# A change to a kernel

A Trainium2 kernel in raw Bass. Each change is traced through the code before it is run; then its result is given, and at the end why.

## The inputs

From the reference program:

~~~python
D_MODEL = 1024
BATCH = 1
SEQ = 256
DEPTH = 2
D_MIX = D_MODEL
GROUP_W = D_MIX // 4
HEAD_DIM = 64
GLA_HEADS = GROUP_W // HEAD_DIM
GLA_GATE_RANK = 16
GLA_GATE_NORMALIZER = 16.0
GLA_CHUNK = 64
FOX_HEADS = GROUP_W // HEAD_DIM
FOX_BLOCK = 128
SSM_HEADS = GROUP_W // HEAD_DIM
SSM_HEAD_DIM = HEAD_DIM
SSM_GROUPS = 2
SSM_STATE = 128
SSM_CONV = 4
SSM_CHUNK = 128
SSM_XBC = GROUP_W + 2 * SSM_GROUPS * SSM_STATE
SC_GROUPS = 4
SC_CONV = 3
D_FF = 2816
EPS = 1e-6
GLA_COLS = 4 * GROUP_W + GLA_GATE_RANK
FOX_COLS = 3 * GROUP_W + FOX_HEADS
SSM_COLS = GROUP_W + SSM_XBC + SSM_HEADS
SC_COLS = 3 * GROUP_W
IN_COLS = GLA_COLS + FOX_COLS + SSM_COLS + SC_COLS
NSA_HEADS = 8
NSA_KV_HEADS = 2
NSA_GROUP = NSA_HEADS // NSA_KV_HEADS
MOBA_HEADS = 8
MIX_WIDTH = (NSA_HEADS + MOBA_HEADS) * HEAD_DIM
ROT_DIM = HEAD_DIM // 4
ROPE_THETA = 500000.0
CMP_LEN = 32
CMP_STRIDE = 16
CMP_HIDDEN = 256
SLC_BLOCK = 64
SLC_TOPN = 16
WINDOW = 512
MOBA_BLOCK = 256
MOBA_TOPK = 3
def setup_inputs(seed=0):
    out = dict(first_inputs(seed))
    for name, value in second_inputs(seed + 1).items():
        if name != "x":
            out[name + "_2"] = value
    return out
def setup_inputs(seed=0):
    import zlib
    import numpy as np
    out = dict(_drawn_inputs(seed))
    spreads = {}
    factors = {'ffn1_norm': 3.231,
     'gla_b_gate': 3.86,
     'gla_norm': 8.0,
     'fox_b_forget': 2.673,
     'fox_q_norm': 6.02,
     'fox_k_norm': 7.46,
     'fox_out_norm': 4.628,
     'ssm_conv_b': 3.214,
     'ssm_norm': 4.972,
     'sc_out_norm': 5.037,
     'ffn2_norm': 5.89,
     'norm_ffn1_2': 8.0,
     'norm_mix_2': 8.0,
     'pos_ck_2': 8.0,
     'pos_cv_2': 18.985,
     'norm_ffn2_2': 8.0,
     'norm_final_2': 7.847}
    for name, (base, spread) in spreads.items():
        noise = np.random.default_rng([zlib.crc32(name.encode()), seed]).standard_normal(out[name].shape)
        drawn = base * np.exp(spread * noise) if base else spread * noise
        out[name] = jnp.asarray(drawn.astype(out[name].dtype))
    for name, factor in factors.items():
        out[name] = (out[name] * factor).astype(out[name].dtype)
    return out
~~~

## The kernel

This version passes the check below. Parts that the changes do not touch are left out, as marked.

~~~python
from contextlib import ExitStack
import numpy as np
import concourse.bass as bass
from concourse import mybir
F32 = mybir.dt.float32
F32R = mybir.dt.float32r
I32 = mybir.dt.int32
ALU = mybir.AluOpType
ACT = mybir.ActivationFunctionType
AX = mybir.AxisListType.X
P = 128
SEQ, D, FF, DEPTH = 256, 1024, 2816, 2
NT = SEQ // P
KD = D // P
GW, HD, H = 256, 64, 4
# ... lines 16 to 34 left out
NCMP = 15
NCT = 16
# ... lines 37 to 40 left out
def slot1(c):
    assert c != NO_SLOT
# ... lines 43 to 49 stand in the diff
          27: (("gla_kv", 7),), 29: (("gla_o", 1),), 30: (("gla_sums", 2),), 31: (("gla_r", 2), ("sc_sums", 3)), 32: (("sc_r", 3),)}
BRANCHES = ("ssd", "fox", "gla", "sc")
GAIN_AT = {"gla": 0, "fox": 2, "ssd": 4, "sc": 6}
KSW, Q0, KVC, GATES, VSW, Q1, M0, MV0, M1, M2, M3, CK, MV1, CV = range(14)
FIRST = {KSW: 0, Q0: 2, KVC: 4, GATES: 6, VSW: 7, Q1: 9, M0: 11, MV0: 13, M1: 15, M2: 17, M3: 19, CK: 21, MV1: 25, CV: 27}
# ... lines 55 to 83 left out
    at, out = 0, {}
# ... lines 85 to 95 left out
        self.of, self.count, self.fulls = {}, [0] * 8, [0] * 8
    def add(self, name, bank, by_slot=None, times=1):
# ... lines 98 to 108 left out
    for T in range(NT):
        for half in range(2):
# ... lines 111 to 113 left out
    for T in range(NT):
        for half in range(2):
# ... lines 116 to 133 left out
        for name, bank in AFTER1.get(c, ()):
# ... lines 135 to 159 left out
        for at, name, bank in ((HID0_TURNED, ("hidT", 0), 7), (KC_DONE, "kc", 7), (CMP_SCORED, "cmp_st", 7), (CMP_BACK, "cmp_s", 2),
                               (CMP_TURNED, "cmp_pt", 2), (HID1_TURNED, ("hidT", 1), 1), (VC_DONE, "vc", 0),
                               (CMP_WEIGHED, ("cmp_o", 0), 2), (CMP_WEIGHED, ("cmp_o", 1), 3)):
# ... lines 163 to 169 left out
GATED = GW + 24
# ... lines 171 to 178 left out
        self.deep = l + blk * DEPTH
        self.each = self.deep + 1
# ... lines 181 to 201 left out
def build(nc, x_d, w_d, gain_d, last_gain_d, par1_d, par2_d, con_d, out_d):
    with ExitStack() as ctx:
        def sb(name, shape, dt=F32):
            return ctx.enter_context(nc.sbuf_tensor(name, shape, dt))
        def sem(name):
            return ctx.enter_context(nc.semaphore(name))
# ... lines 208 to 211 left out
        xs = sb("xs", [P, NT, D])
        turned = sb("turned", [P, KD, 2, SEQ], F32R)
        thi, tlo = turned[:, :, 0, :], turned[:, :, 1, :]
        gain = sb("gain", [P, 3 * KD])
        ones = sb("ones", [P, P])
        root = sb("root", [P, SEQ])
        par = sb("par", [P, max(PAR1_W, PAR2_W)])
# ... lines 219 to 227 stand in the diff
        mix = sb("mix", [P, MIX_W])
        kept = mix[:, 0:4 * SEQ].rearrange("p (s c n) -> p s c n", s=2, c=2)
        twin = [ctx.enter_context(nc.psum_tensor(f"twin{b}", [P, 1024], F32)) for b in range(4)]
        tiles = [twin[s][:].rearrange("p (c n) -> p c n", c=2) for s in range(2)]
        bank = [twin[b // 2][:, (b % 2) * 512:(b % 2 + 1) * 512] for b in range(8)]
        def c_(name):
            return con[:, CON[name][0]:CON[name][1]]
# ... lines 235 to 238 left out
        ident = c_("ident")
# ... lines 240 to 264 left out
        def m1(name, width):
            return mix[:, M1_[name]:M1_[name] + width]
        def m2(name, width):
            return mix[:, M2_[name]:M2_[name] + width]
        s_x = [sem(f"x_loaded{part}") for part in range(3)]
        s_rest = sem("rest_of_con_loaded")
# ... lines 271 to 284 left out
        act_own, dve_own = sem("act_own"), sem("dve_own")
        sm_max = sem("sm_max")
        events = {}
        def ev(name):
            if name not in events:
                events[name] = sem(name)
            return events[name]
        def wait_full(eng, L, name):
            b, _, _, by_slot = L.turns.of[name]
            if by_slot is None:
                eng.wait_ge(bank_full[b], L.fulls(name) + 1)
            else:
                eng.wait_ge(slot_used, L.slot0 + (by_slot + 1 + RING))
        def wait_drained(eng, L, name):
            b, k = L.bank(name)
            eng.wait_ge(bank_read[b], k + 2)
        def claim(pe, L, name):
            b, k = L.bank(name)
            pe.wait_ge(bank_read[b], k + 1)
            return bank[b]
# ... lines 305 to 324 left out
        def psum(L, name):
            return bank[L.bank(name)[0]]
        def full(L, name, ins):
            ins.then_inc(bank_full[L.bank(name)[0]], 1)
        def drained(L, name, ins):
            ins.then_inc(bank_read[L.bank(name)[0]], 1)
        class Own:
# ... lines 332 to 336 left out
            def wait(self):
                self.eng.wait_ge(self.done, self.n)
            def link(self, ins):
                self.step(ins)
                self.wait()
# ... lines 342 to 344 left out
        def factors_of(b):
            name, at, width = {"qk": ("rows", 0, 1024), "ssd": ("rows", 0, 512), "fox": ("rows", 512, 512),
                               "gla": ("attT", 0, 512), "sc": ("attT", 512, 512)}[b]
            return m1(name, at + width)[:, at:]
# ... lines 349 to 362 left out
        def _(sp):
# ... lines 364 to 376 left out
            def layer(l, blk):
# ... lines 378 to 380 left out
                if begun:
                    for n in range(RING):
                        load(L, n)
                        if n < 2:
                            for j in range(2 - n):
                                cols = slice(n * 512 + j * 256, 512 + n * 512 if n else 256 + j * 256)
# ... lines 387 to 425 left out
        def _(pool):
            def split_lo(L, n, i=0):
                place, _ = L.raw_use(n)
                pool.wait_ge(hi_done, L.splits(n) - RING + RING * i)
                cols = split_columns(L, n)
# ... lines 431 to 457 left out
        def _(pe):
# ... lines 459 to 580 left out
            def ffn(L, f, next_norm):
# ... lines 582 to 605 left out
                gate_up(FFN_SLOTS - 5, 1, STEPS // 2 - 1, wide=False)
# ... lines 607 to 609 left out
                    slots.append((base + n, hhi[:, c:c + SEQ], hlo[:, c:c + SEQ], made))
                if next_norm is None:
# ... lines 612 to 620 stand in the diff
                    out = claim(pe, L, ("pt", p, h))
                    wait_drained(pe, L, ("s", p, h))
                    for c in range(3):
                        mm = pe.transpose(out[:, c * P:(c + 1) * P], probs[:, h * 384 + c * P:h * 384 + (c + 1) * P], ident)
                    full(L, ("pt", p, h), mm)
# ... lines 626 to 642 left out
            def first_mixer(L):
                xbcs = m1("xbcs", 6 * SEQ).rearrange("p (t n) -> p t n", t=6)
                fT = m1("fT", 1024).rearrange("p (c t n) -> p c t n", c=2, t=2)
# ... lines 646 to 653 left out
                def gate_logits():
                    out = claim(pe, L, "gla_z")
                    pe.wait_ge(s_par, 16 * L.deep + 16)
# ... lines 657 to 660 left out
                def inputs_turned():
                    out = claim(pe, L, "xsT")
                    pe.wait_ge(ev(f"xbc_act{XBC0}"), L.one)
                    for T in range(NT):
                        for t in range(2):
                            mm = pe.transpose(out[:, T * GW + t * P:T * GW + (t + 1) * P], xbcs[:, t, T * P:(T + 1) * P], ident)
                    full(L, "xsT", mm)
                def rows_turned():
                    out = claim(pe, L, "rowsT")
                    pe.wait_ge(ev("rows_rsp"), L.one)
# ... lines 671 to 692 stand in the diff
                def state_scores(g):
                    out = claim(pe, L, f"sc{g}")
# ... lines 695 to 697 left out
                    pe.matmul(out[:, 0:SEQ], xbcs[:, 2 + g, 0:P], xbcs[:, 4 + g, :], start=True, stop=True, skip_group_check=True)
                    full(L, f"sc{g}", pe.matmul(out[:, SEQ:SEQ + P], xbcs[:, 2 + g, P:SEQ], xbcs[:, 4 + g, P:SEQ], start=True, stop=True, skip_group_check=True))
                def state_outputs():
                    out = claim(pe, L, "ssd_y")
                    for h in range(H):
                        wait = wait_drained if h % 2 == 1 else None
                        if wait:
                            wait(pe, L, f"sc{h // 2}")
                    wait_drained(pe, L, "xsT")
                    Mt, xd = m1("Mt", 1536), m1("xd", 512)
                    for t in range(2):
                        c = t * SEQ
                        for e in range(2):
                            h = 2 * t + e
                            pe.matmul(out[half_rows(e), c:c + SEQ], xd[:, h * HD:(h + 1) * HD], Mt[:, h * 384:h * 384 + SEQ], start=(t == 0), stop=False,
                                      skip_group_check=True)
                        for e in range(2):
                            h = 2 * t + e
                            mm = pe.matmul(out[half_rows(e), c + P:c + SEQ], xd[:, GW + h * HD:GW + (h + 1) * HD], Mt[:, h * 384 + SEQ:(h + 1) * 384], start=False,
                                           stop=True, skip_group_check=True)
                    full(L, "ssd_y", mm)
# ... lines 719 to 732 stand in the diff
                            rows = slice(32 * h, 32 * h + 4)
                            mm = pe.matmul(out[e][:, cols], FL[rows, T * P:(T + 1) * P], FR[rows, 0:(T + 1) * P], start=False, stop=(T == 1), skip_group_check=True)
                            if T == 1:
                                full(L, ("s", t, e), mm)
                def pair_weighted(t):
                    out = claim(pe, L, f"fox_o{t}")
                    wait_drained(pe, L, ("ip", FV))
                    for e in range(2):
                        wait_drained(pe, L, ("pt", t, e))
# ... lines 742 to 751 stand in the diff
                    full(L, f"{b}_r", spread(out, factors_of(b)))
                def keys_turned():
                    out = claim(pe, L, "gla_kd")
# ... lines 755 to 804 left out
                for c in range(2, STAGES1):
# ... lines 806 to 822 left out
                            tail(L, [(FFN_SLOTS + slot1(c) + t, sources[3][:, t, :], rests[3][:, t, :], made) for t in range(2)], wo, (L, 2))
                    if c == 9:
# ... lines 825 to 844 stand in the diff
                        state_scores(1)
                    if c == 21:
# ... lines 847 to 870 left out
            def second_mixer(L):
                kr, qr, mr = m2("kr", 512), m2("qr", 1024), m2("mr", 2048)
                vsw, mv = m2("vsw", 512), m2("mv", 1024)
# ... lines 874 to 894 left out
                def compress(c, s, n, out):
# ... lines 896 to 899 left out
                    for k in range(4):
                        step = 4 * s + k
                        at, wide = (c * NCT + step) * 2 * NCMP, 32 if step < NCT - 1 else 2 * NCMP
# ... lines 903 to 905 left out
                def pair_scores(p):
# ... lines 907 to 914 left out
                    for h in range(2):
                        rows = slice(HD * h, HD * h + HD)
                        pe.matmul(out[h][:, 0:P], q[rows, 0:P], k[rows, 0:P], start=True, stop=False, skip_group_check=True)
                    for h in range(2):
                        rows = slice(HD * h, HD * h + HD)
# ... lines 920 to 954 left out
                def compressed_scores():
# ... lines 956 to 959 left out
                    for r in range(4):
                        mm = pe.matmul(out[32 * r:32 * r + 32, 0:SEQ], m2("kc", 32), qraw[:, r * SEQ:(r + 1) * SEQ], start=True, stop=True,
                                       skip_group_check=True)
# ... lines 963 to 1044 left out
        def _(act):
            def split_hi(L, n, i=0):
# ... lines 1047 to 1049 left out
                cols = split_columns(L, n)
                nc.scalar.copy(whi[:, place, cols], raw[:, place, cols]).then_inc(hi_done, 1)
            def squares(L, w, half):
# ... lines 1053 to 1058 left out
            def upper_x(L, w, half):
                for j in (2 * half, 2 * half + 1):
                    wait_full(act, L, ("norm", w, j))
                    for c in range(2):
                        k = 2 * j + c
                        nc.scalar.activation(turned_x(w, k)[:, 0, :], psum(L, ("norm", w, j))[:, c * SEQ:(c + 1) * SEQ], ACT.Copy,
                                             scale=gain_of(L, w, k)).then_inc(thi_done, 1)
# ... lines 1066 to 1084 left out
            def normalised(L):
                root_kept(L, ("R", "mix"))
                for j in range(KD // 2):
                    act.wait_ge(ev("rescaled"), 4 * L.deep + j + 1)
                    nc.scalar.copy(thi[:, 2 * j:2 * j + 2, :], psum(L, ("norm", 1, j))[:].rearrange("p (k n) -> p k n", k=2)).then_inc(ev("upper_again"), 1)
                    if j != 2:
                        split_hi(L, FFN_SLOTS + AHEAD + 1 + min(j, 2))
            def ffn(L, f, last=False):
                base = f * (FFN_SLOTS + (MIX2 if L.blk else MIX1))
                steps0 = (2 * L.deep + f) * STEPS
                def lower_kept(s, j, up, i=0):
                    act.wait_ge(slot_used, L.slot0 + (base + up + 1 + RING) + RING * i)
                    nc.scalar.copy(kept[:, s], tiles[s][:, :, SEQ:2 * SEQ]).then_inc(lower_done, 1)
                def step(s, j, between, behind, i=0, at=None):
# ... lines 1099 to 1104 left out
                    nc.scalar.copy(hhi[:, c:c + SEQ], tiles[s][:, 1, 0:SEQ]).then_inc(hhi_done, 1)
# ... lines 1106 to 1121 left out
            def first_mixer(L, own):
# ... lines 1123 to 1131 left out
                def with_squares(name, copy, square, done, source, scale=1.0):
                    wait_full(act, L, name)
# ... lines 1134 to 1140 stand in the diff
                    for e in range(2):
                        S, pr = psum(L, ("s", t, e)), m1("P", 1536)[:, (2 * t + e) * 384:(2 * t + e + 1) * 384]
                        for T, cols in ((0, slice(0, P)), (1, slice(P, 3 * P))):
                            f = T * 4 + t * 2 + e
                            ins = nc.scalar.activation(pr[:, cols], S[:, cols], ACT.Exp, bias=m1("nm", 8)[:, f:f + 1], accum_out=m1("rowsum", 8)[:, f:f + 1])
                        drained(L, ("s", t, e), ins)
                def upper(b, i, dst):
                    act.wait_ge(ev(f"{b}_scaled"), L.one)
                    nc.scalar.copy(dst, psum(L, f"{b}_r")[:].rearrange("p (t n) -> p t n", t=2)).then_inc(thi_done, 1)
                act.wait_ge(s_par, 16 * L.deep + 16)
                normalised(L)
                for c in range(STAGES1):
# ... lines 1153 to 1169 left out
                    if c == 24:
                        wait_full(act, L, ("ip", GV))
                        nc.scalar.copy(m1("avs", 256)[0:HD, :], psum(L, ("ip", GV))[HD:2 * HD, 0:GW])
                        drained(L, ("ip", GV), nc.scalar.copy(m1("av", 512), psum(L, ("ip", GV))[:]))
                    if c == 25:
# ... lines 1175 to 1178 left out
                        drained(L, "gla_kd", nc.scalar.copy(kdT[0:HD, 2, :], kd[0:HD, GW:2 * GW]))
# ... lines 1180 to 1191 left out
                    if c == 12:
# ... lines 1193 to 1195 left out
                        nc.scalar.activation(bank[7][:, 0:SEQ], m1("rows", 6 * SEQ)[:, 2 * SEQ:3 * SEQ], ACT.Exp).then_inc(ev("rows_e"), 1)
# ... lines 1197 to 1199 left out
                        nc.scalar.activation(psum(L, "gla_z")[:], ge, ACT.Ln, bias=1.0).then_inc(ev("z_l"), 1)
                    if c == 14:
                        wait_drained(act, L, "gla_z")
                        gb = m1("gates", 1536)[:, 1024:1536]
                        nc.scalar.activation(m1("eb", 512), gb, ACT.Exp, scale=-1.0 / 16)
                        nc.scalar.activation(m1("enb", 512), gb, ACT.Exp, scale=1.0 / 16).then_inc(ev("gla_exp"), 1)
                    if c in SCORED1:
                        pair_exps(SCORED1[c])
                    if c == 23:
                        wait_drained(act, L, "ssd_y")
                        nc.scalar.activation(m1("sq", 1024)[:, 0:512], m1("Y", 1536)[:, 0:512], ACT.Square).then_inc(ev("ssd_squares"), 1)
                    if c == 30:
                        wait_drained(act, L, ("ip", DB))
                        nc.scalar.activation(m1("sq", 1024)[:, 512:1024], m1("dy", 512), ACT.Square).then_inc(ev("sc_squares"), 1)
# ... lines 1214 to 1217 left out
            def second_mixer(L, own):
# ... lines 1219 to 1222 left out
                def taken(m):
                    out = psum(L, ("ip", m))
                    wait_full(act, L, ("ip", m))
                    if m == KVC:
                        src = out[:].rearrange("p (c n) -> p c n", c=2)
                        for g in range(2):
                            nc.scalar.copy(kx[0:HD, :, g, :], src[HD * g:HD * g + HD, :, :])
                            ins = nc.scalar.copy(kx[HD:P, :, g, 0:SEQ - 1], src[HD * g:HD * g + HD, :, 1:SEQ])
                        drained(L, ("ip", m), ins)
                    elif m in (Q0, Q1):
                        act.wait_ge(ev("q_used"), L.l * 2 + (1 + (m == Q1)))
                        c = (m == Q1) * 512
# ... lines 1235 to 1242 stand in the diff
                    act.wait_ge(sm_max, DEPTH * 2 + L.l * PAIRS + (p + 1))
                    for h in range(2):
                        S = psum(L, ("s", p, h))
                        pr = probs_of(p, h)
                        for T, cols in ((0, slice(0, P)), (1, slice(P, 3 * P))):
# ... lines 1248 to 1259 left out
                def sums_kept(p):
                    wait_full(act, L, sums_of(p))
                    source = psum(L, sums_of(p))[:, 0:SEQ]
                    if p < 8:
                        drained(L, sums_of(p), nc.scalar.copy(y_sum[:, p // 2 * SEQ:(p // 2 + 1) * SEQ], source))
                    else:
                        nc.scalar.copy(early[1][:, p - 8, 0, :], source).then_inc(thi_done, 1)
                def upper(at, source):
                    nc.scalar.copy(thi[:, at:at + 2, :], source.rearrange("p (k n) -> p k n", k=2)).then_inc(ev("y_upper"), 1)
                def hidden_exp(c):
                    act.wait_ge(ev(f"gelu_in{c}"), L.one)
                    part = lambda ap: ap.rearrange("p (t n) -> p t n", n=32)[:, :, 0:2 * NCMP]
                    nc.scalar.activation(part(psum(L, ("hidT", c))[:, 128:192]), part(m2("hu", 128)[:, c * 64:c * 64 + 64]), ACT.Exp,
                                         scale=-2.0 * 0.044715 * (2.0 / np.pi) ** 0.5).then_inc(ev(f"gelu_e{c}"), 1)
                for c in range(MIX2):
# ... lines 1275 to 1281 left out
                    if c in TURNED and TURNED[c] == 9:
                        for h in range(2):
                            wait_full(act, L, ("pt", 9, h))
                            kept = m2("pt", 1536)[:, (2 + h) * 384:(3 + h) * 384]
                            drained(L, ("pt", 9, h), nc.scalar.copy(kept, psum(L, ("pt", 9, h))[:, 0:384]))
# ... lines 1287 to 1303 left out
                    if c - 1 == CMP_TURNED:
                        wait_full(act, L, "cmp_pt")
                        drained(L, "cmp_pt", nc.scalar.copy(m2("cpT", 256), psum(L, "cmp_pt")[:, 0:256]))
# ... lines 1307 to 1312 left out
            nc.scalar.dma_start(ident, con_d[:, 0:P]).then_inc(s_con, 16)
# ... lines 1314 to 1327 left out
            for T in range(NT):
                for half in range(2):
                    wait_drained(act, end, ("acc", 1, T, half))
                    h, c = slice(half * 512, half * 512 + 512), P + NT * half + T
                    nc.scalar.activation(mix[:, 4096 + 512 * (2 * T + half):4608 + 512 * (2 * T + half)], x[:, T, h], ACT.Square, scale=D ** -0.5, accum_out=stat[:, c:c + 1]).then_inc(sq_done, 1)
                    if (T, half) == (NT - 1, 0):
                        act.wait_ge(ev("last_root"), 1)
                        act.wait_ge(ev("gained"), 2)
                        nc.scalar.activation(xs[:, 0, 512:D], xs[:, 0, 512:D], ACT.Copy, scale=stat[:, 0:1]).then_inc(ev("first_ready"), 1)
            act.wait_ge(ev("last_root"), NT)
            act.wait_ge(ev("gained"), 2 * NT)
            nc.scalar.activation(xs[:, NT - 1, LEFT:D], xs[:, NT - 1, LEFT:D], ACT.Copy, scale=stat[:, NT - 1:NT]).then_inc(ev("right_ready"), 1)
# ... lines 1340 to 1342 left out
        def _(dve):
# ... lines 1344 to 1351 stand in the diff
                own.link(dve.tensor_scalar(t.bitcast(I32), v.bitcast(I32), 1, None, ALU.logical_shift_right))
                own.link(dve.tensor_scalar(out.bitcast(I32), t.bitcast(I32), -1.0, float(0x5f3759df), ALU.mult, ALU.add))
                for step in range(3):
                    own.link(dve.tensor_tensor(t, vh, out, ALU.mult))
                    own.link(dve.tensor_tensor(t, t, out, ALU.mult))
                    if step < 2:
                        own.link(dve.scalar_tensor_tensor(out, t, 1.5, out, ALU.add, ALU.mult))
                if after is None:
                    return dve.scalar_tensor_tensor(spread_out, each(t), 1.5, each(out), ALU.add, ALU.mult)
                own.link(dve.scalar_tensor_tensor(v, t, 1.5, out, ALU.add, ALU.mult))
                return dve.tensor_tensor(spread_out, each(v), each(after), ALU.mult)
            def roots(own, squares_done, ready):
# ... lines 1364 to 1370 left out
                own.wait()
# ... lines 1372 to 1381 left out
            def lower_x(L, w, half):
                for j in (2 * half, 2 * half + 1):
                    dve.wait_ge(thi_done, 28 * L.deep + ((0, 8, 20)[w] + 2 * j + 2))
                    for c in range(2):
                        k = 2 * j + c
                        xhi, xlo = (turned_x(w, k)[:, i, :] for i in range(2))
                        ins = dve.scalar_tensor_tensor(xlo, psum(L, ("norm", w, j))[:, c * SEQ:(c + 1) * SEQ], gain_of(L, w, k),
# ... lines 1389 to 1404 left out
            def normalised(L):
                wait_drained(dve, L, ("R", "mix"))
                def scaled(j):
                    out = psum(L, ("norm", 1, j))
                    for c in range(2):
                        part = out[:, c * SEQ:(c + 1) * SEQ]
                        ins = dve.scalar_tensor_tensor(part, part, gain_of(L, 1, 2 * j + c), root[:], ALU.mult, ALU.mult)
                    ins.then_inc(ev("rescaled"), 1)
                def lower(j):
                    dve.wait_ge(ev("upper_again"), 4 * L.deep + j + 1)
# ... lines 1415 to 1424 left out
            def ffn(L, f):
                base = f * (FFN_SLOTS + (MIX2 if L.blk else MIX1))
                steps0 = (2 * L.deep + f) * STEPS
                def step(s, j, up, i=0, at=None, wide=True):
                    c = s * SEQ if at is None else at
                    both, gate, h = tiles[s][:, :, 0:SEQ], kept[:, s, 0, :], tiles[s][:, 1, 0:SEQ]
                    if wide:
                        dve.wait_ge(lower_done, (2 * L.deep + f) * (STEPS - 1) + (j + 1) + 2 * i)
                        dve.tensor_tensor(both, both, kept[:, s], ALU.add).then_inc(summed, 1)
                        dve.wait_ge(summed, (2 * L.deep + f) * (STEPS - 1) + (j + 1) + 2 * i)
# ... lines 1435 to 1438 left out
                    dve.tensor_tensor(both, both, root[:].unsqueeze(1).to_broadcast([P, 2, SEQ]), ALU.mult).then_inc(rooted_done, 1)
                    dve.wait_ge(sg_done, steps0 + (j + 1) + 2 * i)
                    dve.tensor_tensor(h, gate, h, ALU.mult).then_inc(hf_done, 1)
# ... lines 1442 to 1447 left out
                    step(1, 3, 9, i)
                step(0, STEPS - 2, FFN_SLOTS - 6)
# ... lines 1450 to 1460 stand in the diff
                    for t, d in enumerate(dst):
                        w = weights[:, t * taps + k:t * taps + k + 1]
                        if back == 0:
                            ins = dve.tensor_scalar(d, src[t], w, None, ALU.mult)
                        else:
                            ins = dve.scalar_tensor_tensor(d[:, back:SEQ], src[t][:, 0:SEQ - back], w, d[:, back:SEQ], ALU.mult, ALU.add)
# ... lines 1467 to 1470 left out
                    if k:
                        own.wait()
                return ins
            def first_mixer(L, own):
# ... lines 1475 to 1481 stand in the diff
                rsp, e, w = m1("rsp", SEQ), bank[7][:, 0:SEQ], bank[7][:, SEQ:2 * SEQ]
                gnb, gna, gb = (m1("gates", 1536)[:, i * 512:(i + 1) * 512] for i in range(3))
                gq, gk, eb, enb = (m1(n, 512) for n in ("gq", "gk", "eb", "enb"))
                rl = m1("rl", 8)
                Y = {"ssd": m1("Y", 1536)[:, 0:512], "fox": m1("Y", 1536)[:, 512:1024], "gla": m1("Y", 1536)[:, 1024:1536], "sc": m1("dy", 512)}
# ... lines 1487 to 1499 left out
                    drained(L, ("ip", ROWS), dve.scalar_tensor_tensor(na, out[:, 0:SEQ], p1("rbias"), nb, ALU.add, ALU.min))
                def logits():
                    wait_full(dve, L, "gla_z")
# ... lines 1503 to 1505 left out
                    own.wait()
                    for t in range(2):
                        ins = dve.scalar_tensor_tensor(gna[:, t * SEQ:(t + 1) * SEQ], z[:, t * SEQ:(t + 1) * SEQ], p1("gbg")[:, t:t + 1],
# ... lines 1509 to 1519 left out
                def log_decay():
# ... lines 1521 to 1524 left out
                    drained(L, "gla_z", ins)
# ... lines 1526 to 1538 left out
                def steps_applied():
                    dt = m1("dt", 8)
                    wait_full(dve, L, "rowsT")
                    drained(L, "rowsT", dve.tensor_copy(dt.rearrange("p (q h) -> p q h", q=2),
                                                        psum(L, "rowsT")[:, 0:SEQ].rearrange("p (q h e) -> p q h e", q=2, h=H)[:, :, :, 2]))
                    wait_full(dve, L, "xsT")
                    wait_drained(dve, L, "rowsT")
                    ins = dve.tensor_tensor(m1("xd", 512).rearrange("p (g n) -> p g n", n=HD), psum(L, "xsT")[:].rearrange("p (g n) -> p g n", n=HD),
                                            bc(dt.unsqueeze(2), [P, 8, HD]), ALU.mult)
                    drained(L, "xsT", ins)
                def decayed(h):
# ... lines 1550 to 1552 left out
                    wait_drained(dve, L, f"seg{h}")
                    ins = dve.tensor_tensor(m1("Mt", 1536)[:, part], psum(L, f"sc{g}")[:, 0:384], m1("Lm", 1536)[:, part], ALU.mult)
                    if h % 2:
                        drained(L, f"sc{g}", ins)
                def normal(name, i):
# ... lines 1558 to 1560 left out
                    drained(L, name, dve.scalar_tensor_tensor(m1("fT", 1024)[:, part], psum(L, name)[:], gain_of_head, m1("fqk", 1024)[:, part], ALU.mult, ALU.mult))
                def state_kept():
# ... lines 1563 to 1567 left out
                    own.wait()
                    wait_drained(dve, L, ("ip", ZG))
                    drained(L, "ssd_y", dve.tensor_tensor(Y["ssd"], out[:], m1("siluz", 512), ALU.mult))
# ... lines 1571 to 1593 stand in the diff
                    for t in range(2):
                        part, g = slice(t * SEQ, (t + 1) * SEQ), GAIN_AT[b] + t
                        ins = dve.scalar_tensor_tensor(out[:, part], out[:, part], p1("ygain")[:, g:g + 1], Y[b][:, part], ALU.mult, ALU.mult)
# ... lines 1597 to 1599 left out
                def lower(b, hi, lo):
                    own.wait()
                    dve.wait_ge(thi_done, 28 * L.deep + (16 + BRANCHES.index(b) + 1))
# ... lines 1603 to 1609 left out
                def states():
                    wait_full(dve, L, "gla_kv")
                    kv = psum(L, "gla_kv")[:, 0:384].rearrange("p (c t n) -> p c t n", c=3, t=2)
                    S = m1("states", 1152)[:, 0:384].rearrange("p (c t n) -> p c t n", c=3, t=2)
                    decay = eb.rearrange("p (t c n) -> p t c n", t=2, c=4)
                    for c in range(3):
# ... lines 1616 to 1621 left out
                        if c < 2:
                            own.wait()
                    drained(L, "gla_kv", ins)
                    wait_drained(dve, L, "gla_kv")
                    own.wait()
                    dve.tensor_tensor(m1("states", 1152)[:, 384:1152].rearrange("p (g e n) -> p g e n", g=6, e=2),
                                      bc(m1("states", 1152)[:, 0:384].rearrange("p (g n) -> p g n", g=6).unsqueeze(2), [P, 6, 2, HD]),
                                      bc(c_("half").unsqueeze(1).unsqueeze(3), [P, 6, 2, HD]), ALU.mult).then_inc(ev("gla_states"), 1)
                for c in range(STAGES1):
# ... lines 1631 to 1634 left out
                    if c == 10:
                        logits()
# ... lines 1637 to 1639 left out
                        log_decay()
                        rows_series()
# ... lines 1642 to 1651 stand in the diff
                        drained(L, ("ip", GQ), dve.scalar_tensor_tensor(gq, psum(L, ("ip", GQ))[:], SCALE, eb, ALU.mult, ALU.mult))
                        decayed(0)
# ... lines 1654 to 1659 left out
                        drained(L, ("ip", GK), dve.tensor_tensor(gk, psum(L, ("ip", GK))[:], enb, ALU.mult))
# ... lines 1661 to 1697 left out
                        drained(L, ("ip", DB), dve.tensor_tensor(Y["sc"], psum(L, ("ip", DB))[:], m1("fT", 1024)[:, 512:1024], ALU.mult))
# ... lines 1699 to 1714 left out
            def second_mixer(L, own):
# ... lines 1716 to 1721 left out
                gate = m2("gate", 64)
                g4 = gate.rearrange("p (t n) -> p t n", t=NT)
                cs, cmx, cfac = m2("cs", 256), m2("cmx", 16), m2("cfac", 16)
                s3, s_part = psum(L, "cmp_s")[:, 0:256].rearrange("p (g n) -> p g n", n=16), psum(L, "cmp_s")[:, 256:272]
                def pair_maxima(p):
# ... lines 1727 to 1729 left out
                    ends = S.rearrange("p h (b n) -> p h b n", b=2)[:, :, :, 0:P]
                    own.link(dve.tensor_tensor(ends, ends, bc(c_("negq").unsqueeze(1).unsqueeze(1), [P, 2, 2, P]), ALU.add))
# ... lines 1732 to 1750 left out
                def rope_products(m):
# ... lines 1752 to 1763 left out
                    ins = dve.tensor_tensor(two(roped_of(m)), source, cos, ALU.mult)
# ... lines 1765 to 1777 left out
                def block_sums(c, pos):
                    if c == 0:
                        wait_drained(dve, L, ("ip", KVC))
                    for g in range(2):
# ... lines 1782 to 1784 left out
                        ins = dve.tensor_tensor(dst, src, bc(p2(pos).unsqueeze(2), [P, NCT, NCMP]), ALU.add)
# ... lines 1786 to 1789 left out
                    drained(L, ("ip", m), dve.tensor_copy(m2("hidT", 512)[:, c * 256:(c + 1) * 256], psum(L, ("ip", m))[:, 0:256]))
                part = lambda ap: ap.rearrange("p (t n) -> p t n", n=32)[:, :, 0:2 * NCMP]
                mine = lambda name, c: part(m2(name, 128)[:, c * 64:(c + 1) * 64])
                def gelu(c):
# ... lines 1794 to 1807 left out
                    for t in range(2):
# ... lines 1809 to 1811 left out
                        ins = dve.tensor_tensor(dst, a, b, ALU.mult)
                    drained(L, ("hidT", 1), ins)
                def moba_remainders(p):
                    dve.wait_ge(thi_done, 28 * L.deep + (16 + p - 7))
# ... lines 1816 to 1821 left out
                for c in range(MIX2):
# ... lines 1823 to 1831 left out
                    if c - 1 == CMP_SCORED:
                        wait_full(dve, L, "cmp_st")
                        drained(L, "cmp_st", dve.tensor_tensor(m2("cpT", 256), psum(L, "cmp_st")[:, 0:256], c_("cmpmask"), ALU.add))
                    if c == LAST[CV] + 1:
                        hidden_kept(1)
                    if c - 1 == CMP_BACK:
                        wait_full(dve, L, "cmp_s")
                        own.link(dve.tensor_reduce(s_part, s3, AX, ALU.max))
                        own.link(dve.tensor_scalar(cmx, s_part, NEG / 10, None, ALU.max))
                        dve.tensor_tensor(s3, s3, bc(cmx.unsqueeze(2), [P, 16, 16]), ALU.subtract).then_inc(ev("cmp_max"), 1)
# ... lines 1842 to 1850 stand in the diff
                        rope_products(ROPE_AT[c])
                    if c in ROPE_AT:
# ... lines 1853 to 1858 left out
                    if c - 2 == CMP_BACK:
# ... lines 1860 to 1865 left out
                        drained(L, "cmp_s", dve.tensor_tensor(cs.rearrange("p (g n) -> p g n", n=16), s3, bc(cfac.unsqueeze(2), [P, 16, 16]), ALU.mult))
# ... lines 1867 to 1872 left out
                    if c - 1 == VC_DONE:
                        wait_full(dve, L, "vc")
                        drained(L, "vc", dve.tensor_tensor(m2("vcd", 512).rearrange("p (g n) -> p g n", g=8), bc(psum(L, "vc")[:, 0:HD].unsqueeze(1), [P, 8, HD]),
# ... lines 1876 to 1885 left out
            dve.memset(ones[:], 1.0).then_inc(ones_set, 1)
# ... lines 1887 to 1905 left out
            for T in range(NT):
                for half in range(2):
                    add_to_x(end, acc, 0.5, half, (T,))
                    cols = slice(half * 512, half * 512 + 512)
# ... lines 1910 to 1931 left out
    for at, picks in ((1, ((0, 0, 1), (1, -1, 0))), (3, ((2, 0, 1), (3, -1, 0))), (5, ((2, 1, 0), (3, 0, 1))), (7, ((0, 1, 0), (1, 0, 1)))):
# ... lines 1933 to 1937 left out
    n, T = np.arange(16)[None, None, None, :], np.arange(NT)[None, :, None, None]
# ... lines 1939 to 1967 left out
    for at, col in columns:
        out[:, at:at + col.shape[1]] = col
    return out
def first_mixer_slots(w_in, w_out):
# ... lines 1972 to 1975 left out
    rows = []
# ... lines 1977 to 1986 left out
def second_mixer_slots(w_in, w_ck1, w_cv1, w_out):
# ... lines 1988 to 1992 left out
    heads = [fm(q[:, :, r].reshape(D, P)) for r in range(4)]
# ... lines 1994 to 2070 left out
~~~

## The check

Each version is built for the chip and then run in the instruction-level simulator with its race detector on. The run must end, and the outputs must be finite and agree with the reference within bounds. A version can fail by a data race, a semaphore race, a deadlock, NaN or inf, wrong values, a read of memory that it has not written, or a refusal by the build. The simulator fills memory that was never written with NaN and refuses most reads of bytes that still belong to an earlier tile.

## Change 1, to the kernel above

~~~diff
--- before.py
+++ after.py
@@ -43,7 +43,7 @@
     return c - (c > NO_SLOT)
 IP_BANK1 = [6, 5, 4, 7] + [6 - m % 2 for m in range(4, CHUNKS1 // 2)]
 SCORED1, TURNED1 = {21: 0, 22: 1}, {22: 0, 23: 1}
-AFTER1 = {9: (("gla_z", 0),), 15: (("xsT", 3), ("qk_sums", 4)), 16: (("rowsT", 2),),
+AFTER1 = {9: (("gla_z", 0),), 15: (("xsT", 3), ("q_sums", 4)), 16: (("rowsT", 2), ("k_sums", 1)),
           17: (("seg0", 0), ("seg1", 1), ("sc0", 7)), 18: (("fox_rq", 2), ("fox_rk", 3)), 19: (("seg2", 0), ("seg3", 1), ("sc1", 4)),
           21: (("ssd_y", 7),), 22: (("fox_o0", 4),), 23: (("fox_o1", 0), ("ssd_sums", 7)),
           24: (("gla_kd", 1), ("gla_att0", 2), ("gla_att1", 3), ("ssd_r", 7)), 25: (("fox_sums", 4),), 26: (("fox_r", 4),),
@@ -219,9 +219,6 @@
         early = [sb(f"early{i}", [P, 4, 2, SEQ], F32R) for i in range(2)]
         yhi, ylo = early[0][:, :, 0, :], early[0][:, :, 1, :]
         con = sb("con", [P, CON_W])
-        identR = sb("identR", [P, P], F32R)
-        maskR = sb("maskR", [P, P], F32R)
-        maskT = sb("maskT", [P, P], F32R)
         hhi = sb("hhi", [P, 2 * NCT * 2 * NCMP], F32R)
         hlo = sb("hlo", [P, 2 * NCT * 2 * NCMP], F32R)
         stat = sb("stat", [P, 256])
@@ -612,9 +609,6 @@
                     last_tail(L, slots, accs)
                 else:
                     tail(L, slots, accs, next_norm)
-            def mask_scores(out, mask):
-                ends = bass.AP(out.tensor, out.offset, [out.ap[0], (2 * P, 2), (1, P)])
-                pe.matmul(ends, identR[:], mask.unsqueeze(1).to_broadcast([P, 2, P]), start=True, stop=False, skip_group_check=True)
             half_rows = lambda h: slice(HD * h, HD * h + HD)
             def turn_probs(L, p, probs):
                 for h in range(2):
@@ -671,22 +665,20 @@
                     for T in range(NT):
                         mm = pe.transpose(out[:, T * P:(T + 1) * P], m1("rsp", SEQ)[:, T * P:(T + 1) * P], ident)
                     full(L, "rowsT", mm)
-                def sums(out, squares, at, groups):
+                def sums(name, squares):
+                    out = claim(pe, L, name)
                     for T in range(NT):
                         for t in range(2):
-                            c = at + T * 4 + t * 2
-                            mm = pe.matmul(out[:, c:c + 2], squares[:, t * SEQ + T * P:t * SEQ + (T + 1) * P], groups, start=(T == 0 and t == 0 and at == 0),
-                                           stop=True, skip_group_check=True)
-                    return mm
+                            c = T * SEQ + t * P
+                            mm = pe.transpose(out[:, c:c + P], squares[:, t * SEQ + T * P:t * SEQ + (T + 1) * P], ident)
+                    full(L, name, mm)
                 def segments(heads):
                     out = {h: claim(pe, L, f"seg{h}") for h in heads}
                     wait_drained(pe, L, "rows_scratch")
-                    for h in heads:
-                        mask_scores(out[h], maskT[:])
                     DL, DR = m1("DL", SEQ), m1("DR", SEQ)
                     for h in heads:
                         rows = slice(32 * h, 32 * h + 4)
-                        pe.matmul(out[h][:, 0:SEQ], DL[rows, 0:P], DR[rows, :], start=False, stop=False, skip_group_check=True)
+                        pe.matmul(out[h][:, 0:SEQ], DL[rows, 0:P], DR[rows, :], start=True, stop=False, skip_group_check=True)
                     for h in heads:
                         rows = slice(32 * h, 32 * h + 4)
                         full(L, f"seg{h}", pe.matmul(out[h][:, SEQ:SEQ + P], DL[rows, P:SEQ], DR[rows, P:SEQ], start=False, stop=True, skip_group_check=True))
@@ -719,14 +711,11 @@
                 def pair_scores(t):
                     out = [claim(pe, L, ("s", t, e)) for e in range(2)]
                     wait_drained(pe, L, "fox_rk")
-                    pe.wait_ge(ev("mask_ready"), L.each)
                     FL, FR = m1("FL", SEQ), m1("FR", SEQ)
-                    for e in range(2):
-                        mask_scores(out[e], maskR[:])
                     for T, cols in ((0, slice(0, P)), (1, slice(P, 3 * P))):
                         for e in range(2):
                             rows = half_rows(e)
-                            pe.matmul(out[e][:, cols], fT[rows, 0, t, T * P:(T + 1) * P], fT[rows, 1, t, 0:(T + 1) * P], start=False, stop=False, skip_group_check=True)
+                            pe.matmul(out[e][:, cols], fT[rows, 0, t, T * P:(T + 1) * P], fT[rows, 1, t, 0:(T + 1) * P], start=(T == 0), stop=False, skip_group_check=True)
                     for T, cols in ((0, slice(0, P)), (1, slice(P, 3 * P))):
                         for e in range(2):
                             h = 2 * t + e
@@ -742,10 +731,9 @@
                     full(L, f"fox_o{t}", weigh(out, lambda e, T: bv[:, T * GW + (2 * t + e) * HD:T * GW + (2 * t + e + 1) * HD],
                                                lambda e: m1("pt", 1536)[:, (2 * t + e) * 384:(2 * t + e + 1) * 384]))
                 def branch_sums(b):
-                    out = claim(pe, L, f"{b}_sums")
                     pe.wait_ge(ev(f"{b}_squares"), L.l * (2 if b == "fox" else 1) + (2 if b == "fox" else 1))
                     c = (b in ("fox", "sc")) * 512
-                    full(L, f"{b}_sums", sums(out, m1("sq", 1024)[:, c:c + 512], 0, ones[:, 0:2] if b == "ssd" else c_("half")))
+                    sums(f"{b}_sums", m1("sq", 1024)[:, c:c + 512])
                 def branch_spread(b):
                     out = claim(pe, L, f"{b}_r")
                     wait_drained(pe, L, f"{b}_sums")
@@ -825,20 +813,19 @@
                         gate_logits()
                     if c == 15:
                         inputs_turned()
-                        out = claim(pe, L, "qk_sums")
                         pe.wait_ge(ev("qk_squares"), L.l * 2 + 1)
-                        sums(out, m1("fsq", 1024)[:, 0:512], 0, c_("half"))
+                        sums("q_sums", m1("fsq", 1024)[:, 0:512])
                     if c == 16:
                         rows_turned()
                         pe.wait_ge(ev("qk_squares"), L.l * 2 + 2)
-                        full(L, "qk_sums", sums(psum(L, "qk_sums"), m1("fsq", 1024)[:, 512:1024], 8, c_("half")))
+                        sums("k_sums", m1("fsq", 1024)[:, 512:1024])
                     if c == 17:
                         segments((0, 1))
                         state_scores(0)
                     if c == 18:
                         for i, name in enumerate(("fox_rq", "fox_rk")):
                             out = claim(pe, L, name)
-                            wait_drained(pe, L, "qk_sums")
+                            wait_drained(pe, L, "q_sums")
                             full(L, name, spread(out, factors_of("qk")[:, i * 512:(i + 1) * 512]))
                     if c == 19:
                         segments((2, 3))
@@ -1134,7 +1121,7 @@
                     nc.scalar.activation(square, source, ACT.Square).then_inc(done, 1)
                     drained(L, name, nc.scalar.activation(copy, source, ACT.Copy, scale=scale))
                 def exp_seg(h):
-                    wait_full(act, L, f"seg{h}")
+                    act.wait_ge(ev("segments_masked"), 2 * L.l + h // 2 + 1)
                     drained(L, f"seg{h}", nc.scalar.activation(m1("Lm", 1536)[:, h * 384:(h + 1) * 384], psum(L, f"seg{h}")[:, 0:384], ACT.Exp))
                 def pair_exps(t):
                     act.wait_ge(sm_max, L.l * 2 + (t + 1))
@@ -1235,8 +1222,8 @@
                         drained(L, ("ip", m), nc.scalar.copy(m2("qraw", 1024)[:, c:c + 512], out[:]))
                     elif m in (GATES, VSW):
                         T = int(m == VSW)
-                        nc.scalar.activation(m2("gate", 64)[:, T * 32:T * 32 + 24], out[:, GW:GATED], ACT.Exp, scale=-1.0).then_inc(ev("gates_exp"), 1)
-                        drained(L, ("ip", m), nc.scalar.copy(m2("vsw", 512)[:, T * GW:(T + 1) * GW], out[:, 0:GW]))
+                        nc.scalar.copy(m2("vsw", 512)[:, T * GW:(T + 1) * GW], out[:, 0:GW])
+                        nc.scalar.activation(out[:, GW:GATED], out[:, GW:GATED], ACT.Exp, scale=-1.0).then_inc(ev("gates_exp"), 1)
                     else:
                         drained(L, ("ip", m), nc.scalar.copy(keep[m], out[:]))
                 def pair_exps(p):
@@ -1344,8 +1331,8 @@
             def inverse_root(own, wide, sums, n, count, after=None):
                 v, vh, t = (sums[:, c:c + n] for c in (32, 64, 96))
                 out = m1("rf", 16)[:, 0:n]
-                spread_out = wide.rearrange("p (g n) -> p g n", n=HD)
-                each = lambda ap: ap.unsqueeze(2).to_broadcast([P, n, HD])
+                spread_out = wide.rearrange("p (g n) -> p g n", n=count)
+                each = lambda ap: ap.unsqueeze(2).to_broadcast([P, n, count])
                 own.step(dve.tensor_scalar(v, sums[:, 0:n], 1.0 / count, EPS, ALU.mult, ALU.add))
                 own.step(dve.tensor_scalar(vh, sums[:, 0:n], -0.5 / count, -0.5 * EPS, ALU.mult, ALU.add))
                 own.wait()
@@ -1450,11 +1437,9 @@
                 step(1, STEPS - 1, FFN_SLOTS - 4, at=2 * SEQ, wide=False)
             def bc(ap, shape):
                 return ap.to_broadcast(shape)
-            def set_masks():
-                dve.wait_ge(s_rest, 16)
-                dve.tensor_copy(identR[:], ident)
-                dve.tensor_copy(maskT[:], c_("negT"))
-                dve.tensor_copy(maskR[:], c_("negq")).then_inc(ev("mask_ready"), 1)
+            def add_mask(mask):
+                ends = twin[0][:].rearrange("p (h b n) -> p h b n", h=2, b=4)[:, :, 0:3:2, :]
+                return dve.tensor_tensor(ends, ends, bc(mask.unsqueeze(1).unsqueeze(1), [P, 2, 2, P]), ALU.add)
             def convolve(own, dst, src, weights, taps):
                 for k in reversed(range(taps)):
                     back = taps - 1 - k
@@ -1475,7 +1460,8 @@
                 xbcs = m1("xbcs", 6 * SEQ).rearrange("p (t n) -> p t n", t=6)
                 sel = c_("sel")
                 two = lambda ap: ap.rearrange("p (t n) -> p t n", t=2)
-                set_masks()
+                if L.deep == 0:
+                    dve.wait_ge(s_rest, 16)
                 dve.wait_ge(s_par, 16 * L.deep + 16)
                 normalised(L)
                 ru, nb, na, ra, rs, rs2 = (m1("rows", 6 * SEQ)[:, i * SEQ:(i + 1) * SEQ] for i in range(6))
@@ -1571,23 +1557,31 @@
                 def pair_maxima(t):
                     for e in range(2):
                         wait_full(dve, L, ("s", t, e))
+                    own.link(add_mask(c_("negq")))
                     S = two(twin[0][:])
                     dve.tensor_reduce(m1("nm", 8)[:, 2 * t:2 * t + 2], S[:, :, 0:P], AX, ALU.max, negate=True)
                     dve.tensor_reduce(m1("nm", 8)[:, 4 + 2 * t:6 + 2 * t], S[:, :, P:3 * P], AX, ALU.max, negate=True).then_inc(sm_max, 1)
+                def segments_masked(heads):
+                    for h in heads:
+                        wait_full(dve, L, f"seg{h}")
+                    add_mask(c_("negT")).then_inc(ev("segments_masked"), 1)
                 def pair_kept(t):
                     for e in range(2):
                         wait_full(dve, L, ("pt", t, e))
                         c = (2 * t + e) * 384
                         drained(L, ("pt", t, e), dve.tensor_copy(m1("pt", 1536)[:, c:c + 384], psum(L, ("pt", t, e))[:, 0:384]))
+                def summed_squares(name, sums, n):
+                    wait_full(dve, L, name)
+                    return dve.tensor_reduce(sums, psum(L, name)[:].rearrange("p (g n) -> p g n", g=n), AX, ALU.add)
                 def factors(b):
+                    n = 4 if b == "ssd" else 8
                     name = f"{b}_sums"
-                    wait_full(dve, L, name)
                     sums = psum(L, name)
+                    own.link(summed_squares(name, sums[:, 0:n], n))
                     if b == "fox":
                         for step in range(2):
                             own.link(dve.tensor_tensor(sums[:, 0:8], sums[:, 0:8], rl, ALU.mult))
-                    ins = inverse_root(own, factors_of(b), sums, 8, P if b == "ssd" else HD, after=rl if b == "fox" else None)
-                    drained(L, name, ins)
+                    drained(L, name, inverse_root(own, factors_of(b), sums, n, P if b == "ssd" else HD, after=rl if b == "fox" else None))
                 def scaled(b):
                     wait_full(dve, L, f"{b}_r")
                     out = psum(L, f"{b}_r")
@@ -1642,10 +1636,15 @@
                     if c == 14:
                         rows_ended()
                     if c == 17:
+                        sums = psum(L, "q_sums")
+                        own.link(summed_squares("q_sums", sums[:, 0:8], 8))
+                        drained(L, "k_sums", summed_squares("k_sums", sums[:, 8:16], 8))
                         steps_applied()
-                        wait_full(dve, L, "qk_sums")
-                        ins = inverse_root(own, factors_of("qk"), psum(L, "qk_sums"), 16, HD)
-                        drained(L, "qk_sums", ins)
+                        wait_drained(dve, L, "k_sums")
+                        own.wait()
+                        drained(L, "q_sums", inverse_root(own, factors_of("qk"), sums, 16, HD))
+                    if c in (18, 20):
+                        segments_masked((c - 18, c - 17))
                     if c == 18:
                         dve.wait_ge(ev("gla_exp"), L.one)
                         wait_full(dve, L, ("ip", GQ))
@@ -1842,9 +1841,12 @@
                     if c in WEIGHED and WEIGHED[c] >= 8:
                         moba_remainders(WEIGHED[c])
                     if c == FIRST[VSW] + 1:
-                        dve.wait_ge(ev("gates_exp"), NT * L.l + NT)
-                        own.link(dve.tensor_scalar(g4[:, :, 0:24], g4[:, :, 0:24], 1.0, None, ALU.add))
-                        own.link(dve.reciprocal(g4[:, :, 0:24], g4[:, :, 0:24]))
+                        for T, m in enumerate((GATES, VSW)):
+                            logits = psum(L, ("ip", m))[:, GW:GATED]
+                            dve.wait_ge(ev("gates_exp"), NT * L.l + T + 1)
+                            own.link(dve.tensor_scalar(logits, logits, 1.0, None, ALU.add))
+                            drained(L, ("ip", m), dve.reciprocal(g4[:, T, 0:24], logits))
+                        wait_drained(dve, L, ("ip", VSW))
                     if c in TURNED and TURNED[c] != 9:
                         pair_kept(TURNED[c])
                     if c in ROPE_AT and ROPE_AT[c] != M3:
~~~

### Trace

1. Inventory, in diff order.
 - `AFTER1`: `qk_sums` (bank 4) becomes `q_sums` (bank 4, stage 15) and `k_sums` (bank 1, stage 16).
 - `identR`, `maskR`, `maskT` are deleted, with `mask_scores`.
 - PE `sums`: four fp32 transposes fill a whole bank, in place of selector matmuls.
 - `segments`, `pair_scores`: `start=True` moves to the first data matmul; the `mask_ready` wait goes.
 - `branch_sums`, stages 15, 16 and 18 follow the new names.
 - ACT `exp_seg` waits `segments_masked`; the gate exp stays in PSUM and the `vsw` copy no longer drains.
 - DVE: `inverse_root` spreads by `count`; `add_mask`, `segments_masked`, `summed_squares`; stages 17, 18, 20; a gate loop that drains `GATES` and `VSW`.

2. PE flags in `segments`. For head h, `out[h][:, 0:SEQ]` has start=True, then `[:, SEQ:SEQ+P]` has start=False. The Trainium skill's PSUM page says a first matmul clears the bits of the whole 2 KiB bank on the quadrants written. Both write 128 partitions, so columns 256:384 find clear bits and overwrite. Each head has its own bank (0 or 1), so no other group is cleared.

3. Flags in `pair_scores`. T=0 writes 0:128 with start=True; T=1 writes 128:384 with start=False and overwrites. The FL/FR pair then adds on both ranges, whose bits are set. Each e has its own bank, and the four matmuls per bank are in order. Every column 0:384 is written before the adds.

4. `add_mask` indexing. `twin[0]` has 1024 columns, h=2, b=4, n=128; `0:3:2` takes b=0 and b=2, so 0:128 and 256:384 in banks 0 and 1. The deleted `ends` pattern was `(2 * P, 2), (1, P)`: the same columns. The operands are one PSUM tensor and one SBUF mask, output fp32 PSUM, which VectorE may do. `negT` serves the segments and `negq` the scores, as before.

5. Do the segments lie in banks 0 and 1 when masked? `seg0`,`seg1` are banks 0,1 and `seg2`,`seg3` are 0,1. `segments_masked` waits full for both heads: (0,1) at c=18, (2,3) at c=20. Could PE overwrite early? PE at c=19 claims both banks, which needs `drained` from both `exp_seg`, and those wait on the mask. Counts: layer 0 gives 1 and 2, layer 1 gives 3 and 4; the ACT wait `2 * L.l + h // 2 + 1` gives 1,1,2,2 and 3,3,4,4. They agree.

6. Could that ring deadlock? DVE c=18 needs seg0 and seg1 full. PE c=17 needs `k_sums` drained for bank 1, done by DVE at c=17 before c=18. Then ACT exp, then `decayed(0)`, which stands after the mask in DVE order. For (2,3), PE c=19 fills after the exps of (0,1). The calls of `exp_seg` in ACT are left out, so their exact stage cannot be traced; nothing printed in DVE before c=20 needs their result for heads 2 and 3.

7. `pair_maxima`: both full waits, `own.link(add_mask(...))` waits for completion, then the reduces. ACT reads after `sm_max`. The VectorE page's warning on same-engine read-after-write is met by that link.

8. Transposed squares. Output column is `T * SEQ + t * P` plus feature; 8 groups of 64 give g = 4T + 2t + e, the old `T * 4 + t * 2` order. For ssd, 4 groups of 128 give g = 2T + t; `inverse_root` with n=4, count=128 spreads to 512 columns in T,t order, equal to eight halves of 64 before. For qk, 16·64 = 1024, the width of `factors_of("qk")`. Column maximum is 256+128+128 = 512, one bank exactly.

9. Is the reduce safe when it writes `sums[:, 0:8]` inside its own input? Result g appears after group g is read, and columns 0 to 7 lie in group 0, consumed by then. `tensor_reduce` has only the 1x program, so no second port runs ahead. For k the output is bank 4 columns 8:16 and the input is bank 1; the q reduce, which reads 8:16, has finished through `own.link`. Scratch columns 32, 64, 96 are overwritten after the reduces only.

10. Stage 17 ordering: after `steps_applied`, `wait_drained(dve, L, "k_sums")` covers the k reduce before `inverse_root` reads 0:16. Then `q_sums` drains and PE c=18 waits for it. Bank 1's earlier user is in left-out lines, but `sums` does `claim(pe, L, name)`. DVE now waits `k_sums` before draining `rowsT`; PE fills `k_sums` at c=16, and `claim` for bank 2 comes again only at c=18, so no circle is visible.

11. `branch_sums`: each name still claims its bank, after the squares wait rather than before. Banks 7, 4, 2, 3 are whole banks. `factors` links the reduce before the fox products and before `inverse_root`, and drains on its last instruction.

12. Removed waits. `set_masks` held `s_rest >= 16`; DVE now holds it at the same place when `L.deep == 0`, first mixer of layer 0, and later layers follow in DVE order. PE's new reads use only `ident`, already used for earlier transposes. The `mask_ready` wait covered only the mask tiles; FL/FR follow `fox_rk` drained as before. No printed line still names `identR` or the masks.

13. Gates. ACT copies `vsw`, then exps `out[:, 256:280]` in PSUM with the increment. Does losing the drain on the copy expose `vsw`? The copy precedes the signalled exp; ScalarE's queue is strict FIFO, which alone speaks of issue. The unsignalled `eb` exp ahead of signalled `enb`, whose readers wait `gla_exp`, shows that the check accepts this chain. DVE's drain then comes after `gates_exp`.

14. Gate counts: T=0 waits 2l+1, T=1 waits 2l+2, against one increment per projection in order GATES, VSW. In DVE's loop GATES is drained before VSW's wait. Q1 begins at 9, after DVE c=8. `own.link` orders the +1 before the reciprocal, and `wait_drained(dve, L, ("ip", VSW))` orders the later gate reads. `g4[:, T, 0:24]` matches 24 logits. Each bank's next drain needs a claim after this one, so increments stay ordered.

15. Weighing. No fault is found on printed lines. The riskiest new access is the mask add over banks 0 and 1 between PE and ACT, closed by the two `wait_full` lines and `act.wait_ge(ev("segments_masked"), ...)`. Left-out ACT placement keeps some doubt about a deadlock, and the reduce onto its own input a little more. The forecast is a pass.

Verdict before the run: it passes the check (chance of passing: 84 in 100).

### Result

The version passed the check.

## Why change 1 passed

A near version failed with a data race:

~~~text
PsumBankConflict: PSUM bank conflict (core 0): DVE READ(twin3) and the earlier Activation READ(twin3) both use PSUM bank 6, partitions 0-31, and nothing orders them: the earlier instruction is Activation instruction #963 and engine DVE is only synchronized with Activation instructions through #962.
Prior Instruction I-10163 : ACT TensorCopy out=[dt.float32@mix_set+6592:[[16600, 128], [1, 256]]] in=[dt.float32@twin3_set:[[1024, 128], [1, 256]]]  update:S[values_kept]++1
[cut]
~~~

From that version to this one:

~~~diff
--- before.py
+++ after.py
@@ -1223,6 +1223,6 @@
                     elif m in (GATES, VSW):
                         T = int(m == VSW)
+                        nc.scalar.copy(m2("vsw", 512)[:, T * GW:(T + 1) * GW], out[:, 0:GW])
                         nc.scalar.activation(out[:, GW:GATED], out[:, GW:GATED], ACT.Exp, scale=-1.0).then_inc(ev("gates_exp"), 1)
-                        nc.scalar.copy(m2("vsw", 512)[:, T * GW:(T + 1) * GW], out[:, 0:GW]).then_inc(ev("values_kept"), 1)
                     else:
                         drained(L, ("ip", m), nc.scalar.copy(keep[m], out[:]))
@@ -1846,5 +1846,4 @@
                             dve.wait_ge(ev("gates_exp"), NT * L.l + T + 1)
                             own.link(dve.tensor_scalar(logits, logits, 1.0, None, ALU.add))
-                            dve.wait_ge(ev("values_kept"), NT * L.l + T + 1)
                             drained(L, ("ip", m), dve.reciprocal(g4[:, T, 0:24], logits))
                         wait_drained(dve, L, ("ip", VSW))
~~~

The tightest place is the gates hunk. ACT and DVE now both work in the projection's PSUM bank: ACT copies `out[:, 0:GW]` and exps `out[:, GW:GATED]`, then DVE adds 1 and takes the reciprocal there. Different columns do not help. The skill's PSUM page gives the rule: two engines may not use one bank and quadrant at once, reads against reads included.

In the passing version the `vsw` copy comes first and the exp carries `gates_exp`. `dve.wait_ge(ev("gates_exp"), NT * L.l + T + 1)` therefore stands behind both ACT instructions. The message words the checker's rule as synchronisation "through #962", so a wait on one ACT compute instruction covers ACT's earlier compute instructions.

The near version signalled the exp (likely #962) and copied afterwards (#963, `values_kept`). Its DVE `tensor_scalar` waited for `gates_exp` only, and `values_kept` guarded just the reciprocal. The message names a DVE READ of bank 6 against that copy; the DVE instruction is not named, but is likely the `tensor_scalar`. Swapping the two ACT lines closes the pair and makes `values_kept` needless.

The linked add, the reciprocal's drain and `wait_drained(dve, L, ("ip", VSW))` order the rest. No run on a chip is shown.

The trace in hindsight. The forecast was right. Step 13 decided the gate hunk: it saw that the copy precedes the signalled exp and that the unsignalled `eb` exp relies on the same chain. It asked only about `vsw`, not about the copy and DVE's add sharing a PSUM bank, so the near fault's pair was not named. Steps 6 and 10 leaned on left-out ACT stages or bank users. The pass settles for the simulator the doubts on deadlock and on the reduce writing `sums[:, 0:8]` inside its input; step 9 had already closed the latter with the 1x program.

To carry over. When a second engine starts to work in a PSUM bank and quadrant after ScalarE has used it, check that its first access is ordered behind ScalarE's last earlier instruction there, whatever columns each uses; an increment on the earlier of two does not cover the later.
